# A change to a kernel

A Trainium2 kernel in raw Bass for eight cores. Each change is traced through the code before it is run; then its result is given, and at the end why.

## The inputs

From the reference program:

~~~python
D_MODEL = 2048
BATCH = 16
SEQ = 256
DEPTH = 1
DEC_BATCH = 4
DEC_SEQ = 2048
PAST_LEN = 256
GRID_W = 64
ATT_HEAD_DIM = 64
V_HEAD_DIM = 2 * ATT_HEAD_DIM
ATT_WIDTH = D_MODEL // 2
N_ATT_HEADS = ATT_WIDTH // V_HEAD_DIM
QK_WIDTH = N_ATT_HEADS * 2 * ATT_HEAD_DIM
SGU_WIDTH = D_MODEL // 2
SGU_GROUP_DIM = 128
N_SGU_GROUPS = SGU_WIDTH // SGU_GROUP_DIM
CHUNK = 128
MIX_WIDTH = ATT_WIDTH + SGU_WIDTH
IN_WIDTH = 2 * QK_WIDTH + ATT_WIDTH + 2 * SGU_WIDTH
D_FF = 4 * D_MODEL
Q_BLOCK = 128
ROPE_BASE = 10000.0
EPS = 1e-6
kernel_name = "hybrid_diffattn_sgu_dit_step"
def setup_inputs(seed: int = 0) -> dict:
    key = jax.random.key(seed)
    ks = jax.random.split(key, 24)
    f32 = jnp.float32
    nrm = lambda k, s, sc: jax.random.normal(k, s, f32) * sc
    L, D = DEPTH, D_MODEL
    return {
        "x_prompt": nrm(ks[0], (BATCH, SEQ, D), 1.0),
        "x_sample": nrm(ks[1], (DEC_BATCH, DEC_SEQ, D), 1.0),
        "cache_k": nrm(ks[2], (DEC_BATCH, L, PAST_LEN, N_ATT_HEADS, 2, ATT_HEAD_DIM), 1.0),
        "cache_v": nrm(ks[3], (DEC_BATCH, L, PAST_LEN, N_ATT_HEADS, V_HEAD_DIM), 1.0),
        "c": nrm(ks[4], (DEC_BATCH, D), 1.0),
        "c_ctx": nrm(ks[5], (D,), 1.0),
        "w_ada": nrm(ks[6], (L, D, 6 * D), 0.5 * D ** -0.5),
        "b_ada": nrm(ks[7], (L, 6 * D), 0.02),
        "norm1_w": 1.0 + nrm(ks[8], (L, D), 0.02),
        "norm2_w": 1.0 + nrm(ks[9], (L, D), 0.02),
        "w_in": nrm(ks[10], (L, D, IN_WIDTH), D ** -0.5),
        "q_norm_w": 1.0 + nrm(ks[11], (L, ATT_HEAD_DIM), 0.02),
        "k_norm_w": 1.0 + nrm(ks[12], (L, ATT_HEAD_DIM), 0.02),
        "lambda_q1": nrm(ks[13], (L, ATT_HEAD_DIM), 0.1),
        "lambda_k1": nrm(ks[14], (L, ATT_HEAD_DIM), 0.1),
        "lambda_q2": nrm(ks[15], (L, ATT_HEAD_DIM), 0.1),
        "lambda_k2": nrm(ks[16], (L, ATT_HEAD_DIM), 0.1),
        "subln_w": 1.0 + nrm(ks[17], (L, V_HEAD_DIM), 0.02),
        "sgu_norm_w": 1.0 + nrm(ks[18], (L, SGU_WIDTH), 0.02),
        "w_s": nrm(ks[19], (L, N_SGU_GROUPS, CHUNK, CHUNK), CHUNK ** -0.5),
        "b_s": 1.0 + nrm(ks[20], (L, N_SGU_GROUPS, CHUNK), 0.01),
        "w_o": nrm(ks[21], (L, MIX_WIDTH, D), MIX_WIDTH ** -0.5),
        "w_ff1": nrm(ks[22], (L, D, D_FF), D ** -0.5),
        "w_ff2": nrm(ks[23], (L, D_FF, D), D_FF ** -0.5),
    }
~~~

## The kernel

This version passes the check below. Parts that the changes do not touch are left out, as marked.

~~~python
import math
from contextlib import ExitStack
import numpy as np
import concourse.bass as bass
import concourse.mybir as mybir
from concourse.bass_utils import run_bass_kernel_spmd
F32 = mybir.dt.float32
BF16 = mybir.dt.bfloat16
AF = mybir.ActivationFunctionType
ALU = mybir.AluOpType
D = 2048
NCORES = 8
EPS = 1e-6
LAM_INIT = 0.8 - 0.6 * math.exp(-0.3 * 0)
NTOK = 1536
NALL = 2560
NKEY = 2816
HALF = 768
class _Node:
    __slots__ = ("eng", "signal", "dma")
class Sched:
    def __init__(self, nc, es):
# ... lines 23 to 25 left out
        self.esem = {e: es.enter_context(nc.semaphore("c_" + e)) for e in self.eng}
# ... lines 27 to 32 left out
    def _wait(self, eng, sem_name, sem, val):
        if self.waited[eng].get(sem_name, 0) >= val:
            return
        self.eng[eng].wait_ge(sem, val)
        self.waited[eng][sem_name] = val
    def add(self, eng, fn, reads=(), writes=(), key=None):
# ... lines 39 to 53 left out
        ins = fn(self.eng[eng])
# ... lines 55 to 57 left out
        if key is not None:
            name = "d_" + str(key)
            if name not in self.dsem:
                self.dsem[name] = self.es.enter_context(self.nc.semaphore(name))
# ... lines 62 to 75 left out
    def fence(self):
        out = []
        for f in self.eng:
            if self.cnt[f] > 0:
                nd = _Node()
                nd.eng, nd.dma, nd.signal = f, False, ("c_" + f, self.esem[f], self.cnt[f])
                out.append(nd)
        for name, sem in self.dsem.items():
            nd = _Node()
            nd.eng, nd.dma, nd.signal = "sp", True, (name, sem, 16 * self.dcnt[name])
            out.append(nd)
        return out
    def nodes(self, keys):
        out = {}
        for k in keys:
            w = self.last_w.get(k)
            if w is not None:
                out[id(w)] = w
            for nd in self.readers.get(k, ()):
                out[id(nd)] = nd
        return list(out.values())
    def seed(self, keys, nodes):
        for k in keys:
            self.readers[k] = list(nodes)
    def barrier(self, engines=("pe", "act", "dve", "pool", "sp")):
        for e in engines:
            for f in self.eng:
                if self.cnt[f] > 0:
                    self._wait(e, "c_" + f, self.esem[f], self.cnt[f])
            for name, sem in self.dsem.items():
                self._wait(e, name, sem, 16 * self.dcnt[name])
        self.last_w = {}
        self.readers = {}
class Bump:
    def __init__(self, t, off, end):
        self.t, self.off, self.end = t, off, end
    def take(self, n, dt=BF16):
        w = n * (2 if dt == F32 else 1)
        assert self.off + w <= self.end, (self.off, w, self.end)
        ap = self.t[:, self.off:self.off + w]
        self.off += w
        return ap.bitcast(F32) if dt == F32 else ap
class Ring:
    def __init__(self, name, tiles):
        self.name = name
        self.tiles = tiles
        self.i = 0
    def next(self):
        j = self.i % len(self.tiles)
        self.i += 1
        return self.tiles[j], (self.name, j)
def build_program():
    nc = bass.Bass("TRN2", target_bir_lowering=False)
    def din(name, shape):
        return nc.dram_tensor(name, list(shape), F32, kind="ExternalInput").ap()
    def dout(name, shape):
        return nc.dram_tensor(name, list(shape), F32, kind="ExternalOutput").ap()
# ... lines 133 to 143 left out
    gsc = nc.dram_tensor("gate_rows", [4, D], F32)
    def flat(t):
        return t.rearrange("p k n -> p (k n)")
    def xrows(tt):
        if tt < 4:
            return xp[tt * 128:(tt + 1) * 128, :]
        return xs[(tt - 4) * 128:(tt - 3) * 128, :]
    def yrows(tt):
        if tt < 4:
            return yp[tt * 128:(tt + 1) * 128, :]
        return ys[(tt - 4) * 128:(tt - 3) * 128, :]
    top = ExitStack()
    _body(nc, top, locals())
    return nc
def _body(nc, top, L):
    globals().update({k: v for k, v in L.items() if k not in ("nc", "top")})
    with top:
        S = Sched(nc, top)
        A = S.add
        def sbt(es, name, shape, dt=F32):
            return es.enter_context(nc.sbuf_tensor(name, list(shape), dt))
        def pst(es, name, shape, dt=F32):
            return es.enter_context(nc.psum_tensor(name, list(shape), dt))
        pg = Ring("pg", [pst(top, "pg%d" % i, [128, 512]) for i in range(2)])
        pS = Ring("pS", [pst(top, "pS%d" % i, [128, 512]) for i in range(2)])
        pO = [pst(top, "pO%d" % i, [128, 512]) for i in range(2)]
        pTf = [pst(top, "pT%d" % i, [128, 512]) for i in range(2)]
        pTb = [t[:].bitcast(BF16) for t in pTf]
        pT = Ring("pT", pTb)
        p6_tiles = [pg.tiles[0], pg.tiles[1], pS.tiles[0], pS.tiles[1], pO[0], pO[1]]
        p6_names = [("pg", 0), ("pg", 1), ("pS", 0), ("pS", 1), ("pO", 0), ("pO", 1)]
        p6_i = [0]
        def p6_next():
            j = p6_i[0] % 6
            p6_i[0] += 1
            return p6_tiles[j], p6_names[j]
        identb = sbt(top, "identb", [128, 128], BF16)
        identf = sbt(top, "identf", [128, 128])
        bones = sbt(top, "bones", [128, 128], BF16)
        perm = sbt(top, "perm", [128, 128], BF16)
        epsc = sbt(top, "epsc", [128, 1])
        A1 = sbt(top, "A1", [128, 16, 2]); S1 = sbt(top, "S1", [128, 16, 2])
        A2 = sbt(top, "A2", [128, 16, 2]); S2 = sbt(top, "S2", [128, 16, 2])
        scT = sbt(top, "scT", [128, 16, 2], BF16)
        nw2_t = sbt(top, "nw2_t", [128, 16])
        attT = sbt(top, "attT", [128, 8, NTOK], BF16)
        shr = sbt(top, "shr", [128, 16384], BF16)
        def sguT_ap(g, c0, n):
            return shr[:, g * NTOK + c0:g * NTOK + c0 + n]
        qkw_t = sbt(top, "qkw_t", [128, 2])
        neglam = sbt(top, "neglam", [128, 1])
        subw = sbt(top, "subw", [128, 128])
        st_a = Ring("st_a", [sbt(top, "st_a%d" % i, [128, 8]) for i in range(4)])
        st_b = Ring("st_b", [sbt(top, "st_b%d" % i, [128, 8]) for i in range(4)])
        A("pool", lambda e: e.dma_start(out=identb[:], in_=c_ident), writes=["identb"], key="identb")
        A("sp", lambda e: e.dma_start(out=identf[:], in_=c_ident), writes=["identf"], key="identf")
# ... lines 200 to 206 left out
        with ExitStack() as p0:
            lam_t = sbt(p0, "lam_t", [128, 256]); lam_p = sbt(p0, "lam_p", [128, 128]); lam_s = sbt(p0, "lam_s", [128, 4])
            A("sp", lambda e: e.dma_start(out=lam_t[:], in_=lamv), writes=["lam_t"], key="lam_t")
            for j in range(2):
# ... lines 211 to 213 left out
                A("dve", lambda e, j=j: e.reduce_sum(out=lam_s[:, j:j + 1], in_=lam_p[:, j * 64:(j + 1) * 64], axis=mybir.AxisListType.X),
                  reads=[("lam_p", j)], writes=[("lam_s", j)])
                A("act", lambda e, j=j: e.activation(out=lam_s[:, 2 + j:3 + j], in_=lam_s[:, j:j + 1], func=AF.Exp),
                  reads=[("lam_s", j)], writes=[("lam_e", j)])
            A("dve", lambda e: e.tensor_tensor(out=neglam[:], in0=lam_s[:, 3:4], in1=lam_s[:, 2:3], op=ALU.subtract),
# ... lines 219 to 234 left out
                def mm(e, wt=wt, pt=pt):
                    for kc in range(16):
                        ins = e.matmul(pt[0:2, :], lhsT=scT[:, kc, :], rhs=wt[:, kc, :], start=(kc == 0), stop=(kc == 15))
                    return ins
# ... lines 239 to 244 left out
                def tr(e, pt=pt, chunk=chunk):
                    for kc in range(16):
                        c0 = chunk * D + kc * 128
                        ins = e.transpose(pt[:, kc * 2:kc * 2 + 2], mod[0:2, c0:c0 + 128], identf[0:2, 0:2])
                    return ins
# ... lines 250 to 256 left out
        MODC = [("modc", i) for i in range(2)]
# ... lines 258 to 267 left out
        def norm_tr(xn, xnr, Acol, Scol, r, dst, dst_res, col0):
            for q in range(2):
                pt, pr = pT.next()
                def tr(e, pt=pt, q=q):
                    for j in range(8):
                        kc = q * 8 + j
                        ins = e.transpose(pt[:, j * 128:(j + 1) * 128], xn[:, kc * 128:(kc + 1) * 128], identb[:])
                    return ins
                A("pe", tr, reads=[xnr, "identb"], writes=[pr])
                for j in range(8):
                    kc = q * 8 + j
                    if q == 0:
                        A("act", lambda e, pt=pt, j=j, kc=kc: e.activation(out=dst(kc, col0, 128), in_=pt[:, j * 128:(j + 1) * 128], func=AF.Identity,
                                                                          bias=Scol[:, kc, r:r + 1], scale=Acol[:, kc, r:r + 1]),
                          reads=[pr] + MODC, writes=[(dst_res, kc)])
                    else:
                        A("dve", lambda e, pt=pt, j=j, kc=kc: e.tensor_scalar(out=dst(kc, col0, 128), in0=pt[:, j * 128:(j + 1) * 128],
                                                                             scalar1=Acol[:, kc, r:r + 1], scalar2=Scol[:, kc, r:r + 1],
                                                                             op0=ALU.mult, op1=ALU.add),
                          reads=[pr] + MODC, writes=[(dst_res, kc)])
        with ExitStack() as pf:
            hT_own = sbt(pf, "hT_own", [128, 16, NTOK], BF16)
            def hTs(kc, c0, n):
                if c0 < NTOK:
                    return hT_own[:, kc, c0:c0 + n]
                return shr[:, kc * 1024 + (c0 - NTOK):kc * 1024 + (c0 - NTOK) + n]
            with ExitStack() as pn:
                xt_ring = Ring("xt", [sbt(pn, "xt%d" % i, [128, D]) for i in range(2)])
                xn_ring = Ring("xn", [sbt(pn, "xn%d" % i, [128, D], BF16) for i in range(2)])
                prev = None
                for tt in range(20):
# ... lines 299 to 301 left out
                    if prev is not None:
                        norm_tr(prev[0], prev[1], A1, S1, 0 if prev[2] < 4 else 1, hTs, ("hT", prev[2]), prev[2] * 128)
                    prev = cur
                norm_tr(prev[0], prev[1], A1, S1, 1, hTs, ("hT", prev[2]), prev[2] * 128)
                S.barrier()
            ARENA = 50700
            arena = sbt(pf, "arena", [128, ARENA], BF16)
            if True:
                ar = Bump(arena, 0, ARENA)
                def tk3(a_, b_, dt=BF16):
                    return ar.take(a_ * b_, dt).rearrange("p (a b) -> p a b", b=b_)
                wsm = Ring("wsm", [tk3(16, 128) for i in range(5)])
                W_END = ar.off
                cosT = ar.take(2048); sinT = ar.take(2048)
                A("pool", lambda e: e.dma_start(out=cosT[:], in_=c_cos), writes=["cosT"], key="cosT")
                A("pool", lambda e: e.dma_start(out=sinT[:], in_=c_sin), writes=["sinT"], key="sinT")
                qz = [tk3(2, NTOK) for p in range(2)]
                kT = [ar.take(NKEY) for p in range(2)]
                vv = [tk3(22, 130) for p in range(2)]
                ckb = Ring("ckb", [tk3(2, 128) for i in range(2)])
                wa2 = Ring("wa2", [tk3(16, 128) for i in range(2)])
                mch = Ring("mch", [ar.take(128, F32)[0:2, :] for i in range(2)])
                badaT_t = ar.take(64, F32)
                tf = Ring("tf", [ar.take(512, F32) for i in range(4)])
                tb_ring = Ring("tbf", [ar.take(512) for i in range(4)])
                PT_ring = Ring("PT", [ar.take(512) for i in range(4)])
                o_raw = [tk3(4, 130, F32) for c in range(2)]
                a0_b = [tk3(2, 128, F32) for b in range(2)]
                o_b = [tk3(2, 128, F32) for b in range(2)]
                on_b = [tk3(2, 128) for b in range(2)]
                A("sp", lambda e: e.dma_start(out=badaT_t[:], in_=badaT), writes=["badaT_t"], key="badaT_t")
                for p in range(2):
                    A("dve", lambda e, p=p: e.memset(qz[p][64:128, 0, :], 0.0), writes=[("qpad", p, 0)])
                    A("dve", lambda e, p=p: e.memset(qz[p][0:64, 1, :], 0.0), writes=[("qpad", p, 1)])
                    A("dve", lambda e, p=p: e.memset(vv[p][:, :, 128:130], 1.0), writes=[("vones", p)])
                s_ring = Ring("pS", [pS.tiles[0], pS.tiles[1]])
                pj_tiles = [pg.tiles[0], pg.tiles[1], pTf[1]]
                pj_names = [("pg", 0), ("pg", 1), ("pT", 1)]
                pj_i = [0]
                pm, pmb, pmr = pTf[0], pTb[0], ("pT", 0)
                def pj_next():
                    j = pj_i[0] % 3
                    pj_i[0] += 1
                    return pj_tiles[j], pj_names[j]
                class Posts:
                    def __init__(self):
                        self.t = 0
                        self.q = []
                        self.n = 0
                    def post(self, delay, fn):
                        self.q.append((self.t + delay, self.n, fn))
                        self.n += 1
                    def tick(self):
                        self.t += 1
                        while True:
                            due = [x for x in self.q if x[0] <= self.t]
                            if not due:
                                return
                            x = min(due)
                            self.q.remove(x)
                            x[2]()
                    def flush(self):
                        while self.q:
                            self.tick()
                FP = Posts()
                MP = Posts()
                pm_held = [None]
                def pm_free():
                    fn, pm_held[0] = pm_held[0], None
                    if fn is not None:
                        fn()
                def pm_use(emit, consume):
                    pm_free()
                    emit()
                    pm_held[0] = consume
                    FP.post(1, lambda: pm_free() if pm_held[0] is consume else None)
                wslab = {}
                def w_dma(h, kind):
                    wt, wr = wsm.next()
                    row = {"q": 0, "k": 8, "v": 16}[kind] + h
                    A("pool", lambda e: e.dma_start(out=flat(wt[:]), in_=w_in[row, :, :]), writes=[wr], key=wr)
                    wslab[(h, kind)] = (wt, wr)
                def c_dma(h):
                    kt, kr = ckb.next()
                    A("pool", lambda e: e.dma_start(out=kt[:], in_=ck[:, h * 128:(h + 1) * 128].rearrange("(t p) n -> p t n", p=128)), writes=[kr], key=kr)
                    wslab[(h, "c")] = (kt, kr)
                ada_slots = {}
                ada_i = [0]
                def ada_dma(k):
                    wt, wr = wa2.next()
                    A("pool", lambda e: e.dma_start(out=flat(wt[:]), in_=w_adaB[k, :, :]), writes=[wr], key=wr)
                    ada_slots[k] = (wt, wr)
                def ada_unit():
                    k = ada_i[0]
                    if k >= 64:
                        return
                    ada_i[0] += 1
                    ci, j = k // 16, k % 16
                    wt, wr = ada_slots.pop(k)
                    if ci < 2:
                        dst = S2 if ci == 0 else A2
                        def mm(e):
                            for kc in range(16):
                                ins = e.matmul(pm[:, 0:2], lhsT=wt[:, kc, :], rhs=scT[:, kc, :], start=(kc == 0), stop=(kc == 15))
                            return ins
                        pm_use(lambda: A("pe", mm, reads=[wr, "scT"], writes=[pmr]),
                               lambda: A("dve", lambda e: e.tensor_tensor(out=dst[:, j, :], in0=pm[:, 0:2], in1=badaT_t[:, ci * 32 + 2 * j:ci * 32 + 2 * j + 2], op=ALU.add),
                                         reads=[pmr, "badaT_t"], writes=[("modc2", ci, j)]))
                        if k == 31:
                            def fin():
                                for r in range(2):
                                    A("dve", lambda e, r=r: e.scalar_tensor_tensor(out=A2[:, :, r], in0=A2[:, :, r], scalar=1.0, in1=nw2_t[:], op0=ALU.add, op1=ALU.mult),
                                      reads=[("modc2", 1, jj) for jj in range(16)] + ["nw2_t"], writes=[("modc2", 1, jj) for jj in range(16)])
                            FP.post(2, fin)
                    else:
                        gi = ci - 2
                        mt, mr = mch.next()
                        A("sp", lambda e: e.dma_start(out=mt[:], in_=badaG[gi, :, j * 128:(j + 1) * 128]), writes=[mr], key=mr)
                        def mm(e):
                            for kc in range(16):
                                ins = e.matmul(pm[0:2, 0:128], lhsT=scT[:, kc, :], rhs=wt[:, kc, :], start=(kc == 0), stop=(kc == 15))
                            return ins
                        def fin():
                            A("dve", lambda e: e.tensor_tensor(out=mt[:], in0=pm[0:2, 0:128], in1=mt[:], op=ALU.add), reads=[pmr, mr], writes=[mr])
                            A("sp", lambda e: e.dma_start(out=gsc[2 * gi:2 * gi + 2, j * 128:(j + 1) * 128], in_=mt[:]), reads=[mr], writes=[("gsc", gi, j)], key=("gsc", k % 2))
                        pm_use(lambda: A("pe", mm, reads=[wr, "scT"], writes=[pmr]), fin)
                    if k + 2 < 64:
                        FP.post(2, lambda: ada_dma(k + 2))
                def blk_chain(h, kind, tb, pt, pr):
                    p = h % 2
                    wcol = 0 if kind == "q" else 1
                    c0 = tb * 512
                    st = {}
                    def c1():
                        sq, sqr = tb_ring.next()
                        A("act", lambda e: e.activation(out=sq[:], in_=pt[:], func=AF.Square), reads=[pr], writes=[sqr])
                        st["sq"] = (sq, sqr)
                    def c2():
                        sq, sqr = st["sq"]
                        pm_use(lambda: A("pe", lambda e: e.matmul(pm[:], lhsT=bones[:], rhs=sq[:], start=True, stop=True), reads=[sqr, "bones"], writes=[pmr]), c3)
                    def c3():
                        rs, rsr = tf.next()
                        A("act", lambda e: e.activation(out=rs[:], in_=pm[:], func=AF.Ln, bias=epsc[:, 0:1], scale=1.0), reads=[pmr, "epsc"], writes=[rsr])
                        A("act", lambda e: e.activation(out=rs[:], in_=rs[:], func=AF.Exp, scale=-0.5), reads=[rsr], writes=[rsr])
                        st["rs"] = (rs, rsr)
                    def c4():
                        rs, rsr = st["rs"]
                        zt, zr = tf.next() if tb == 0 else tb_ring.next()
                        A("dve", lambda e: e.scalar_tensor_tensor(out=zt[:], in0=pt[:], scalar=qkw_t[:, wcol:wcol + 1], in1=rs[:], op0=ALU.mult, op1=ALU.mult),
                          reads=[pr, rsr, "qkw"], writes=[zr])
                        st["z"] = (zt, zr)
                    def c5():
                        zt, zr = st["z"]
                        if tb == 0:
                            if kind == "q":
                                for c in range(2):
                                    A("act", lambda e, c=c: e.activation(out=qz[p][64 * c:64 * c + 64, c, 0:512], in_=zt[64 * c:64 * c + 64, :], func=AF.Copy),
                                      reads=[zr], writes=[("q", p, c, 0)])
                            else:
                                A("dve", lambda e: e.tensor_copy(out=kT[p][:, 0:512], in_=zt[:]), reads=[zr], writes=[("kT", p, 0)])
                                def tr(e):
                                    for j in range(4):
                                        ins = e.transpose(pm[:, j * 128:(j + 1) * 128], zt[:, j * 128:(j + 1) * 128], identf[:])
                                    return ins
                                pm_use(lambda: A("pe", tr, reads=[zr, "identf"], writes=[pmr]), c7)
                            return
                        A("pe", lambda e: e.matmul(pt[:], lhsT=perm[:], rhs=zt[:], start=True, stop=True), reads=[zr, "perm"], writes=[pr])
                        t1, t1r = tf.next()
                        r0 = (tb - 1) * 512
                        A("pool", lambda e: e.tensor_tensor(out=t1[:], in0=zt[:], in1=cosT[:, r0:r0 + 512], op=ALU.mult), reads=[zr, "cosT"], writes=[t1r])
                        st["t1"] = (t1, t1r)
                    def c7():
                        so, sor = tf.next()
                        A("act", lambda e: e.activation(out=so[:], in_=pm[:], func=AF.Copy), reads=[pmr], writes=[sor])
                        A("sp", lambda e: e.dma_start(out=sk[:, h * 128:(h + 1) * 128].rearrange("(t p) n -> p t n", p=128), in_=so[:].rearrange("p (t n) -> p t n", n=128)),
                          reads=[sor], key=sor)
                    def c6():
                        if tb == 0:
                            return
                        t1, t1r = st["t1"]
                        t2, t2r = tf.next()
                        r0 = (tb - 1) * 512
                        A("dve", lambda e: e.tensor_tensor(out=t2[:], in0=pt[:], in1=sinT[:, r0:r0 + 512], op=ALU.mult), reads=[pr, "sinT"], writes=[t2r])
                        if kind == "k":
                            A("dve", lambda e: e.tensor_tensor(out=kT[p][:, c0:c0 + 512], in0=t1[:], in1=t2[:], op=ALU.add), reads=[t1r, t2r], writes=[("kT", p, tb)])
                        else:
                            for c in range(2):
                                A("dve", lambda e, c=c: e.tensor_tensor(out=qz[p][64 * c:64 * c + 64, c, c0:c0 + 512], in0=t1[64 * c:64 * c + 64, :], in1=t2[64 * c:64 * c + 64, :],
                                                                        op=ALU.add), reads=[t1r, t2r], writes=[("q", p, c, tb)])
                    for d, fn in ((1, c1), (2, c2), (4, c4), (5, c5), (6, c6)):
                        FP.post(d, fn)
                def fill(h):
                    p = h % 2
                    def tick():
                        FP.tick()
                    def blk(kind, tb):
                        wt, wr = wslab[(h, kind)]
                        pt, pr = pj_next()
                        for u in range(4):
                            tick()
                            def mm(e, u=u):
                                for kc in range(4 * u, 4 * u + 4):
                                    ins = e.matmul(pt[:], lhsT=wt[:, kc, :], rhs=hTs(kc, tb * 512, 512), start=(kc == 0), stop=(kc == 15))
                                return ins
                            A("pe", mm, reads=[wr] + [("hT", tb * 4 + j) for j in range(4)], writes=[pr])
                            if u == 3:
                                blk_chain(h, kind, tb, pt, pr)
                            yield
                    def vgrp(tb):
                        wt, wr = wslab[(h, "v")]
                        pt, pr = pj_next()
                        for u in range(4):
                            tick()
                            def mm(e, u=u):
                                for kc in range(16):
                                    ins = e.matmul(pt[:, u * 128:(u + 1) * 128], lhsT=hTs(kc, tb * 512 + u * 128, 128), rhs=wt[:, kc, :], start=(kc == 0), stop=(kc == 15))
                                return ins
                            A("pe", mm, reads=[wr] + [("hT", tb * 4 + u)], writes=[pr])
                            if u == 3:
                                def ev():
                                    A("act", lambda e: e.activation(out=vv[p][:, tb * 4:tb * 4 + 4, 0:128], in_=pt[:].rearrange("p (t n) -> p t n", n=128), func=AF.Copy),
                                      reads=[pr], writes=[("vv", p, tb)])
                                    if tb == 0:
                                        so, sor = tf.next()
                                        A("act", lambda e: e.activation(out=so[:], in_=pt[:], func=AF.Copy), reads=[pr], writes=[sor])
                                        A("sp", lambda e: e.dma_start(out=sv[:, h * 128:(h + 1) * 128].rearrange("(t p) n -> p t n", p=128), in_=so[:].rearrange("p (t n) -> p t n", n=128)),
                                          reads=[sor], key=sor)
                                FP.post(1, ev)
                            yield
                    def cache():
                        tick()
                        kt, kr = wslab[(h, "c")]
                        def tr(e):
                            for j in range(2):
                                ins = e.transpose(pmb[:, j * 128:(j + 1) * 128], kt[:, j, :], identb[:])
                            return ins
                        pm_use(lambda: A("pe", tr, reads=[kr, "identb"], writes=[pmr]),
                               lambda: A("dve", lambda e: e.tensor_copy(out=kT[p][:, NALL:NKEY], in_=pmb[:, 0:256]), reads=[pmr], writes=[("kT", p, 5)]))
                        yield
                    def ada(n):
                        if h == 0:
                            return
                        for _ in range(n):
                            tick()
                            ada_unit()
                            yield
                    A("pool", lambda e: e.dma_start(out=vv[p][:, 20:22, 0:128], in_=cv[:, h * 128:(h + 1) * 128].rearrange("(t p) n -> p t n", p=128)),
                      writes=[("vv", p, 5)], key=("cvv", p))
                    yield from blk("k", 1)
                    yield from ada(1)
# ... lines 552 to 566 left out
                    yield from ada(1)
                    yield from vgrp(3)
                    yield from blk("k", 3)
                    yield from ada(1)
                    yield from vgrp(4)
                    yield from blk("k", 4)
                    if h + 1 < 8:
                        FP.post(3, lambda: w_dma(h + 1, "v"))
                    yield from ada(1)
                    yield from blk("q", 0)
                    yield from ada(1)
                    FP.flush()
                FILL_UNITS = 4 * 13 + 1 + 8
                LATK = list(range(4, 22))
                BLOCKS = [(512, LATK), (768, LATK), (0, [0, 1]), (1024, LATK), (256, [2, 3]), (1280, LATK)]
                steps = [(h, q0, kt, ki, len(keys)) for h in range(8) for (q0, keys) in BLOCKS for ki, kt in enumerate(keys)]
                fills = {h: fill(h) for h in range(8)}
                filled = [0] * 9
                def pull(h):
                    if h >= 8 or filled[h] < 0:
                        return False
                    try:
                        next(fills[h])
                        filled[h] += 1
                        return True
                    except StopIteration:
                        filled[h] = -1
                        return False
                def drain(h):
                    while pull(h):
                        pass
                s_of = {}
                def s_mm(si):
                    if si >= len(steps):
                        return
                    h, q0, kt, ki, n = steps[si]
                    if filled[h] >= 0:
                        drain(h)
                    p = h % 2
                    ps_, psr = s_ring.next()
                    A("pe", lambda e: e.matmul(ps_[:], lhsT=kT[p][:, kt * 128:(kt + 1) * 128], rhs=qz[p][:, :, q0:q0 + 256], start=True, stop=True),
                      reads=[("kT", p, kt // 4)] + [x for c in range(2) for x in (("qpad", p, c), ("q", p, c, q0 // 512))], writes=[psr])
                    s_of[si] = (ps_, psr)
                pO_res = [("pO", 0), ("pO", 1)]
                fin_i = [0]
                fin_busy = [False, False]
                def finish(h, q0):
                    z = fin_i[0] % 2
                    fin_i[0] += 1
                    if fin_busy[z]:
                        MP.flush()
                    fin_busy[z] = True
                    sb_, sbr = st_b.next()
                    sc_, scr = st_a.next()
                    orw, a0_t, o_t, on_t = o_raw[z], a0_b[z], o_b[z], on_b[z]
                    for b in range(2):
                        A("dve", lambda e, b=b: e.tensor_copy(out=orw[:, 2 * b:2 * b + 2, 0:129], in_=pO[b][:, 0:260].rearrange("p (a b) -> p a b", b=130)[:, :, 0:129]),
                          reads=[pO_res[b]], writes=[("oraw", z, b)])
                    ORAW = [("oraw", z, b) for b in range(2)]
                    def f1():
                        A("dve", lambda e: e.reciprocal(out=sb_[:, 0:4], in_=orw[:, :, 128]), reads=ORAW, writes=[sbr])
                        odd = sb_[:, 0:4].rearrange("p (a b) -> p a b", b=2)[:, :, 1]
                        A("dve", lambda e: e.tensor_scalar(out=odd, in0=odd, scalar1=neglam[:, 0:1], scalar2=None, op0=ALU.mult),
                          reads=[sbr, "neglam"], writes=[sbr])
                    def f2():
                        for b in range(2):
                            A("dve", lambda e, b=b: e.tensor_scalar(out=a0_t[:, b, :], in0=orw[:, 2 * b, 0:128], scalar1=sb_[:, 2 * b:2 * b + 1], scalar2=None, op0=ALU.mult),
                              reads=ORAW + [sbr], writes=[("a0", z, b)])
                        for b in range(2):
                            A("dve", lambda e, b=b: e.scalar_tensor_tensor(out=o_t[:, b, :], in0=orw[:, 2 * b + 1, 0:128], scalar=sb_[:, 2 * b + 1:2 * b + 2], in1=a0_t[:, b, :],
                                                                           op0=ALU.mult, op1=ALU.add),
                              reads=ORAW + [sbr, ("a0", z, b)], writes=[("o_t", z, b)])
                    def f3():
                        A("dve", lambda e: e.tensor_tensor(out=a0_t, in0=o_t, in1=o_t, op=ALU.mult),
                          reads=[("o_t", z, b) for b in range(2)], writes=[("a0", z, b) for b in range(2)])
                        A("dve", lambda e: e.reduce_sum(out=sc_[:, 0:2], in_=a0_t, axis=mybir.AxisListType.X), reads=[("a0", z, b) for b in range(2)], writes=[scr])
                    def f4():
                        A("act", lambda e: e.activation(out=sc_[:, 4:6], in_=sc_[:, 0:2], func=AF.Ln, bias=epsc[:, 0:1], scale=1.0 / 128), reads=[scr, "epsc"], writes=[scr])
                        A("act", lambda e: e.activation(out=sc_[:, 4:6], in_=sc_[:, 4:6], func=AF.Exp, scale=-0.5), reads=[scr], writes=[scr])
                    def f5():
                        for b in range(2):
                            A("dve", lambda e, b=b: e.scalar_tensor_tensor(out=on_t[:, b, :], in0=o_t[:, b, :], scalar=sc_[:, 4 + b:5 + b], in1=subw[:], op0=ALU.mult, op1=ALU.mult),
                              reads=[("o_t", z, b), scr, "subw"], writes=[("on_t", z, b)])
                    def f6():
                        def tr(e):
                            for b in range(2):
                                ins = e.transpose(pmb[:, b * 128:(b + 1) * 128], on_t[:, b, :], identb[:])
                            return ins
                        A("pe", tr, reads=[("on_t", z, b) for b in range(2)] + ["identb"], writes=[pmr])
                    def f7():
                        A("dve", lambda e: e.tensor_copy(out=attT[:, h, q0:q0 + 256], in_=pmb[:, 0:256]), reads=[pmr], writes=[("attT", h, q0)])
                    def f8():
                        fin_busy[z] = False
                        pm_use(f6, f7)
                    for d, fn in ((1, f1), (2, f2), (3, f3), (4, f4), (6, f5), (8, f8)):
                        MP.post(d, fn)
                for kd in ("k", "q", "v"):
                    w_dma(0, kd)
                c_dma(0)
                ada_dma(0)
                ada_dma(1)
                drain(0)
                s_mm(0)
                s_mm(1)
                NS = len(steps) // 8
                for si, (h, q0, kt, ki, n) in enumerate(steps):
                    p = h % 2
                    MP.tick()
                    ps_, psr = s_of.pop(si)
                    P, Pr = PT_ring.next()
                    A("act", lambda e, ps_=ps_, P=P: e.activation(out=P[:], in_=ps_[:], func=AF.Exp, scale=0.125), reads=[psr], writes=[Pr])
                    want = ((si % NS) + 1) * FILL_UNITS // (NS - 3)
                    if h + 1 < 8 and ki == 0:
                        want = max(want, filled[h + 1] + 1)
                    while h + 1 < 8 and 0 <= filled[h + 1] < want:
                        if not pull(h + 1):
                            break
                    if h == 7:
                        FP.tick()
                        if si % 8 == 3:
                            ada_unit()
                    s_mm(si + 2)
                    for b in range(2):
                        def av(e, P=P, b=b, kt=kt, ki=ki, p=p, n=n):
                            for c in range(2):
                                ins = e.matmul(pO[b][:, c * 130:c * 130 + 129], lhsT=P[:, c * 256 + b * 128:c * 256 + b * 128 + 128], rhs=vv[p][:, kt, 0:129],
                                               start=(ki == 0 and c == 0), stop=(ki == n - 1), skip_group_check=True)
                            return ins
                        A("pe", av, reads=[Pr, ("vones", p), ("vv", p, kt // 4)], writes=[pO_res[b]])
                    if ki == n - 1:
                        finish(h, q0)
                MP.flush()
                FP.flush()
                while ada_i[0] < 64:
                    ada_unit()
                    FP.flush()
            MODC2 = [("modc2", ci, j) for ci in range(2) for j in range(16)]
            f1 = S.fence()
            tl = Bump(arena, W_END, ARENA)
            wbt = [tl.take(4096) for _ in range(2)]
            R2 = tl.off
            wg = [tl.take(4096) for _ in range(4)]
            gg_ring = Ring("gg", [tl.take(1024, F32) for _ in range(2)])
            gn_ring = Ring("gn", [tl.take(1024) for _ in range(3)])
            sgw = tl.take(1024, F32)
            wsb = tl.take(1024)
            bsb = tl.take(1024, F32)
            mt_ring = Ring("mt", [tl.take(512, F32) for _ in range(3)])
            S.seed([("wg", i) for i in range(4)] + [("gg", i) for i in range(2)] + [("gn", i) for i in range(3)] + ["sgw", "wsb", "bsb"]
                   + [("mt", i) for i in range(3)] + [("wb", 0), ("wb", 1)], f1)
            wb = Ring("wb", [wbt[0], wbt[1], shr[:, 12288:16384]])
            def wcol(wt, kc, c0, n):
                return wt[:, kc * 256 + c0:kc * 256 + c0 + n]
            pend_w = []
            def w_load(src):
                wt, wr = wb.next()
                A("pool", lambda e: e.dma_start(out=wt, in_=src), writes=[wr], key=wr)
                pend_w.append((wt, wr))
            w_order = []
            for half in range(2):
# ... lines 727 to 730 left out
            def w_more():
                if w_pos[0] < len(w_order):
                    w_load(w_order[w_pos[0]])
                    w_pos[0] += 1
            hT_oth = [("hT", t) for t in range(12, 20)]
            S.seed([("sguT", q, tt) for q in range(2) for tt in range(12)] + [("wb", 2)], S.nodes(hT_oth))
            sg3 = shr[:, 0:12288].rearrange("p (g t) -> p g t", t=NTOK)
            def u_dma(gi):
                wt, wr = wsm.next()
                A("pool", lambda e: e.dma_start(out=flat(wt), in_=w_in[24 + gi, :, :]), writes=[wr], key=wr)
                return wt, wr
# ... lines 742 to 747 left out
            for gi in range(8):
                wu, wur = us[gi]
                for tb in range(3):
                    pt, pr = p6_next()
                    def mm(e, pt=pt, wu=wu, tb=tb):
                        for kc in range(16):
                            ins = e.matmul(pt[:], lhsT=wu[:, kc, :], rhs=hTs(kc, tb * 512, 512), start=(kc == 0), stop=(kc == 15))
                        return ins
                    A("pe", mm, reads=[wur] + [("hT", tb * 4 + j) for j in range(4)], writes=[pr])
# ... lines 757 to 776 left out
                    def mm(e, pt=pt, nb=nb):
                        for kc in range(16):
                            ins = e.matmul(pt[:], lhsT=hTs(kc, tt * 128, 128), rhs=wgv[:, 2 * nb:2 * nb + 2, kc, :], start=(kc == 0), stop=(kc == 15))
                        return ins
# ... lines 781 to 784 left out
                def post():
                    A("dve", lambda e: e.tensor_tensor(out=sa[:, 3:4], in0=sa[:, 0:1], in1=sa[:, 1:2], op=ALU.add), reads=[sar], writes=[sar])
                    A("dve", lambda e: e.tensor_scalar(out=sa[:, 3:4], in0=sa[:, 3:4], scalar1=1.0 / 1024, scalar2=None, op0=ALU.mult), reads=[sar], writes=[sar])
                    A("dve", lambda e: e.tensor_tensor(out=sa[:, 4:5], in0=sa[:, 3:4], in1=sa[:, 3:4], op=ALU.mult), reads=[sar], writes=[sar])
                    A("dve", lambda e: e.scalar_tensor_tensor(out=sa[:, 5:6], in0=sa[:, 2:3], scalar=1.0 / 1024, in1=sa[:, 4:5], op0=ALU.mult, op1=ALU.subtract),
                      reads=[sar], writes=[sar])
                    A("act", lambda e: e.activation(out=sa[:, 6:7], in_=sa[:, 5:6], func=AF.Sqrt, bias=epsc[:, 0:1], scale=1.0), reads=[sar, "epsc"], writes=[sar])
                    A("dve", lambda e: e.reciprocal(out=sa[:, 6:7], in_=sa[:, 6:7]), reads=[sar], writes=[sar])
                    A("dve", lambda e: e.tensor_scalar(out=gg, in0=gg, scalar1=sa[:, 3:4], scalar2=sa[:, 6:7], op0=ALU.subtract, op1=ALU.mult), reads=[ggr, sar], writes=[ggr])
                    A("dve", lambda e: e.tensor_tensor(out=gn, in0=gg, in1=sgw, op=ALU.mult), reads=[ggr, "sgw"], writes=[gnr])
# ... lines 795 to 797 left out
                        def mx(e, pm_=pm_, q=q):
                            for j in range(4):
                                g = q * 4 + j
                                ins = e.matmul(pm_[:, j * 128:(j + 1) * 128], lhsT=gn[:, g * 128:(g + 1) * 128], rhs=wsb[:, g * 128:(g + 1) * 128], start=True, stop=True)
                            return ins
# ... lines 803 to 829 left out
            def ytile(half, nb):
                c = slice(nb * 256, nb * 256 + 256)
                if half == 0:
                    return [(yp[:, c], 0, 4), (ys[0:256, c], 4, 2)]
                return [(ys[256:1024, c], 0, 6)]
            def xtile(nb):
                return xs[256:1024, nb * 256:nb * 256 + 256]
            def rows(ap):
                return ap.rearrange("(t p) n -> p t n", p=128)
# ... lines 839 to 843 left out
            def fused_add(pt, pr, ti, nb, gi, r):
                tmp, tmr = tmp_ring.next()
                c = slice(nb * 256, nb * 256 + 256)
                A("dve", lambda e: e.tensor_tensor(out=tmp, in0=pt[:, 0:256], in1=gates[gi * 2 + r][:, c], op=ALU.mult), reads=[pr, ("gates", gi * 2 + r)], writes=[tmr])
                A("dve", lambda e: e.tensor_tensor(out=acc[:, ti, c], in0=acc[:, ti, c], in1=tmp, op=ALU.add), reads=[tmr, ("acc", ti, nb)], writes=[("acc", ti, nb)])
            for half in range(2):
# ... lines 850 to 856 left out
                        def mm(e, pt=pt, wt=wt, tt=tt):
                            for kc in range(16):
                                lt = attT[:, kc, tt * 128:(tt + 1) * 128] if kc < 8 else sguT_ap(kc - 8, tt * 128, 128)
                                ins = e.matmul(pt[:, 0:256], lhsT=lt, rhs=wcol(wt, kc, 0, 256), start=(kc == 0), stop=(kc == 15))
                            return ins
# ... lines 862 to 884 left out
                        def tr(e, pt=pt, q=q):
                            for j in range(8):
                                kc = q * 8 + j
                                ins = e.transpose(pt[:, j * 128:(j + 1) * 128], xn[:, kc * 128:(kc + 1) * 128], identb[:])
                            return ins
# ... lines 890 to 918 left out
                for rd in range(4):
                    for fb in range(8):
                        wt, wr = pend_w.pop(0)
                        for (fj, c0, cn) in ((0, 0, 512), (1, 0, 512), (0, 512, 256), (1, 512, 256)):
                            fc = fb * 2 + fj
                            pt, pr = p6_next()
                            def mm(e, pt=pt, wt=wt, fj=fj, c0=c0, cn=cn):
                                for kc in range(16):
                                    ins = e.matmul(pt[:, 0:cn], lhsT=wcol(wt, kc, fj * 128, 128), rhs=h2T[:, kc, c0:c0 + cn], start=(kc == 0), stop=(kc == 15))
                                return ins
# ... lines 929 to 940 left out
                            def mm(e, pt=pt, wt=wt, ti=ti):
                                for fc in range(16):
                                    ins = e.matmul(pt[:, 0:256], lhsT=aT[:, fc, ti * 128:(ti + 1) * 128], rhs=wcol(wt, fc, 0, 256), start=(fc == 0), stop=(fc == 15))
                                return ins
# ... lines 945 to 956 left out
def _rope_tables(order):
    n_freq = 16
    freqs = (10000.0 ** (-np.arange(n_freq, dtype=np.float32) / n_freq)).astype(np.float32)
    r = (order // 64).astype(np.float32)
    col = (order % 64).astype(np.float32)
    ang_r = r[:, None] * freqs
    ang_c = col[:, None] * freqs
    ang = np.concatenate([ang_r, ang_r, ang_c, ang_c], axis=-1)
    cos = np.cos(ang).astype(np.float32).T
    sin = np.sin(ang).astype(np.float32).T
    return np.ascontiguousarray(np.concatenate([cos, cos], 0)), np.ascontiguousarray(np.concatenate([sin, sin], 0))
# ... lines 968 to 979 left out
_NC_CACHE = {}
def kernel(x_prompt, x_sample, cache_k, cache_v, c, c_ctx, w_ada, b_ada, norm1_w, norm2_w, w_in,
# ... lines 982 to 987 left out
    def slabs(w, n):
        k, c = w.shape
        return np.ascontiguousarray(w.reshape(16, 128, c // n, n).transpose(2, 1, 0, 3).reshape(c // n, 128, 16 * n))
    wa_, wi_, w2_, ba_ = f(w_ada)[0], f(w_in)[0], f(w_ff2)[0], f(b_ada)[0]
    shared = {
# ... lines 993 to 996 left out
        "qkw": np.ascontiguousarray(np.stack([np.tile(f(q_norm_w)[0], 2), np.tile(f(k_norm_w)[0], 2)], axis=1)),
# ... lines 998 to 1040 left out
~~~

## The check

Each version is built for the chip and then run in the instruction-level simulator with its race detector on. The run must end, and the outputs must be finite and agree with the reference within bounds. A version can fail by a data race, a semaphore race, a deadlock, NaN or inf, wrong values, a read of memory that it has not written, or a refusal by the build. The simulator fills memory that was never written with NaN and refuses most reads of bytes that still belong to an earlier tile.

## Change 1, to the kernel above

~~~diff
--- before.py
+++ after.py
@@ -315,7 +315,7 @@
                 cosT = ar.take(2048); sinT = ar.take(2048)
                 A("pool", lambda e: e.dma_start(out=cosT[:], in_=c_cos), writes=["cosT"], key="cosT")
                 A("pool", lambda e: e.dma_start(out=sinT[:], in_=c_sin), writes=["sinT"], key="sinT")
-                qz = [tk3(2, NTOK) for p in range(2)]
+                qz = [ar.take(NTOK) for p in range(2)]
                 kT = [ar.take(NKEY) for p in range(2)]
                 vv = [tk3(22, 130) for p in range(2)]
                 ckb = Ring("ckb", [tk3(2, 128) for i in range(2)])
@@ -331,10 +331,7 @@
                 on_b = [tk3(2, 128) for b in range(2)]
                 A("sp", lambda e: e.dma_start(out=badaT_t[:], in_=badaT), writes=["badaT_t"], key="badaT_t")
                 for p in range(2):
-                    A("dve", lambda e, p=p: e.memset(qz[p][64:128, 0, :], 0.0), writes=[("qpad", p, 0)])
-                    A("dve", lambda e, p=p: e.memset(qz[p][0:64, 1, :], 0.0), writes=[("qpad", p, 1)])
                     A("dve", lambda e, p=p: e.memset(vv[p][:, :, 128:130], 1.0), writes=[("vones", p)])
-                s_ring = Ring("pS", [pS.tiles[0], pS.tiles[1]])
                 pj_tiles = [pg.tiles[0], pg.tiles[1], pTf[1]]
                 pj_names = [("pg", 0), ("pg", 1), ("pT", 1)]
                 pj_i = [0]
@@ -454,9 +451,7 @@
                         zt, zr = st["z"]
                         if tb == 0:
                             if kind == "q":
-                                for c in range(2):
-                                    A("act", lambda e, c=c: e.activation(out=qz[p][64 * c:64 * c + 64, c, 0:512], in_=zt[64 * c:64 * c + 64, :], func=AF.Copy),
-                                      reads=[zr], writes=[("q", p, c, 0)])
+                                A("act", lambda e: e.activation(out=qz[p][:, 0:512], in_=zt[:], func=AF.Copy), reads=[zr], writes=[("q", p, 0)])
                             else:
                                 A("dve", lambda e: e.tensor_copy(out=kT[p][:, 0:512], in_=zt[:]), reads=[zr], writes=[("kT", p, 0)])
                                 def tr(e):
@@ -485,9 +480,7 @@
                         if kind == "k":
                             A("dve", lambda e: e.tensor_tensor(out=kT[p][:, c0:c0 + 512], in0=t1[:], in1=t2[:], op=ALU.add), reads=[t1r, t2r], writes=[("kT", p, tb)])
                         else:
-                            for c in range(2):
-                                A("dve", lambda e, c=c: e.tensor_tensor(out=qz[p][64 * c:64 * c + 64, c, c0:c0 + 512], in0=t1[64 * c:64 * c + 64, :], in1=t2[64 * c:64 * c + 64, :],
-                                                                        op=ALU.add), reads=[t1r, t2r], writes=[("q", p, c, tb)])
+                            A("dve", lambda e: e.tensor_tensor(out=qz[p][:, c0:c0 + 512], in0=t1[:], in1=t2[:], op=ALU.add), reads=[t1r, t2r], writes=[("q", p, tb)])
                     for d, fn in ((1, c1), (2, c2), (4, c4), (5, c5), (6, c6)):
                         FP.post(d, fn)
                 def fill(h):
@@ -579,7 +572,7 @@
                 FILL_UNITS = 4 * 13 + 1 + 8
                 LATK = list(range(4, 22))
                 BLOCKS = [(512, LATK), (768, LATK), (0, [0, 1]), (1024, LATK), (256, [2, 3]), (1280, LATK)]
-                steps = [(h, q0, kt, ki, len(keys)) for h in range(8) for (q0, keys) in BLOCKS for ki, kt in enumerate(keys)]
+                steps = [(h, q0, keys[2 * ki], ki, len(keys) // 2) for h in range(8) for (q0, keys) in BLOCKS for ki in range(len(keys) // 2)]
                 fills = {h: fill(h) for h in range(8)}
                 filled = [0] * 9
                 def pull(h):
@@ -603,10 +596,18 @@
                     if filled[h] >= 0:
                         drain(h)
                     p = h % 2
-                    ps_, psr = s_ring.next()
-                    A("pe", lambda e: e.matmul(ps_[:], lhsT=kT[p][:, kt * 128:(kt + 1) * 128], rhs=qz[p][:, :, q0:q0 + 256], start=True, stop=True),
-                      reads=[("kT", p, kt // 4)] + [x for c in range(2) for x in (("qpad", p, c), ("q", p, c, q0 // 512))], writes=[psr])
-                    s_of[si] = (ps_, psr)
+                    if h == 7 and si % 2 == 1:
+                        bk, bkr = [pg.tiles[0], pg.tiles[1]], [("pg", 0), ("pg", 1)]
+                    else:
+                        bk, bkr = [pS.tiles[0], pS.tiles[1]], [("pS", 0), ("pS", 1)]
+                    def fn(e):
+                        for j in range(2):
+                            for c in range(2):
+                                ins = e.matmul(bk[c][:, j * 256:j * 256 + 256], lhsT=kT[p][64 * c:64 * c + 64, (kt + j) * 128:(kt + j) * 128 + 128],
+                                               rhs=qz[p][64 * c:64 * c + 64, q0:q0 + 256], start=True, stop=True)
+                        return ins
+                    A("pe", fn, reads=[("kT", p, (kt + j) // 4) for j in range(2)] + [("q", p, q0 // 512)], writes=bkr)
+                    s_of[si] = (bk, bkr)
                 pO_res = [("pO", 0), ("pO", 1)]
                 fin_i = [0]
                 fin_busy = [False, False]
@@ -667,32 +668,36 @@
                 ada_dma(1)
                 drain(0)
                 s_mm(0)
-                s_mm(1)
                 NS = len(steps) // 8
                 for si, (h, q0, kt, ki, n) in enumerate(steps):
                     p = h % 2
                     MP.tick()
-                    ps_, psr = s_of.pop(si)
-                    P, Pr = PT_ring.next()
-                    A("act", lambda e, ps_=ps_, P=P: e.activation(out=P[:], in_=ps_[:], func=AF.Exp, scale=0.125), reads=[psr], writes=[Pr])
-                    want = ((si % NS) + 1) * FILL_UNITS // (NS - 3)
-                    if h + 1 < 8 and ki == 0:
+                    bk, bkr = s_of.pop(si)
+                    Ps = []
+                    for c in range(2):
+                        P, Pr = PT_ring.next()
+                        A("act", lambda e, t=bk[c], P=P: e.activation(out=P, in_=t[:], func=AF.Exp, scale=0.125), reads=[bkr[c]], writes=[Pr])
+                        Ps.append((P, Pr))
+                    want = ((si % NS) + 1) * FILL_UNITS // (NS - 2)
+                    if h + 1 < 8:
                         want = max(want, filled[h + 1] + 1)
                     while h + 1 < 8 and 0 <= filled[h + 1] < want:
                         if not pull(h + 1):
                             break
                     if h == 7:
                         FP.tick()
-                        if si % 8 == 3:
+                        if si % 4 == 2:
                             ada_unit()
-                    s_mm(si + 2)
+                    s_mm(si + 1)
+                    MP.tick()
                     for b in range(2):
-                        def av(e, P=P, b=b, kt=kt, ki=ki, p=p, n=n):
-                            for c in range(2):
-                                ins = e.matmul(pO[b][:, c * 130:c * 130 + 129], lhsT=P[:, c * 256 + b * 128:c * 256 + b * 128 + 128], rhs=vv[p][:, kt, 0:129],
-                                               start=(ki == 0 and c == 0), stop=(ki == n - 1), skip_group_check=True)
+                        def av(e, Ps=Ps, b=b, kt=kt, ki=ki, p=p, n=n):
+                            for j in range(2):
+                                for c in range(2):
+                                    ins = e.matmul(pO[b][:, c * 130:c * 130 + 129], lhsT=Ps[c][0][:, j * 256 + b * 128:j * 256 + b * 128 + 128], rhs=vv[p][:, kt + j, 0:129],
+                                                   start=(ki == 0 and c == 0 and j == 0), stop=(ki == n - 1 and j == 1), skip_group_check=True)
                             return ins
-                        A("pe", av, reads=[Pr, ("vones", p), ("vv", p, kt // 4)], writes=[pO_res[b]])
+                        A("pe", av, reads=[Ps[0][1], Ps[1][1], ("vones", p)] + [("vv", p, (kt + j) // 4) for j in range(2)], writes=[pO_res[b]])
                     if ki == n - 1:
                         finish(h, q0)
                 MP.flush()
~~~

### Trace

1. Hunks in order.
- `qz[p]` becomes [128, 1536] bf16, half the former size.
- The `qpad` memsets and `s_ring` go.
- `c5` and `c6` write q over all 128 partitions under `("q", p, tb)`.
- `steps` pairs key tiles: `kt = keys[2*ki]`, `n = len(keys)//2`.
- `s_mm` issues four K=64 matmuls into two banks, `pS0/pS1`, or `pg0/pg1` when `h == 7` and `si` is odd.
- Main loop: lookahead 1, two exps per step, a new `want`, ada at `si % 4 == 2`, a second `MP.tick()`, four matmuls per `av`.
The body of `add` and lines 552 to 566 of `fill` are left out; tracking is taken from the printed `reads`/`writes`.

2. `qz`. Arena use falls by 2 × 1536 elements. `c5` writes columns 0:512 as `("q", p, 0)`; `c6` writes `c0:c0+512` as `("q", p, tb)`. `s_mm` reads `("q", p, q0 // 512)`: q0 = 512, 768 give 1; 0, 256 give 0; 1024, 1280 give 2. Names agree, and `drain(h)` with its closing `FP.flush()` precedes the first read of a head. All 128 partitions are written, so no padding is read. The removed memsets carried only the `qpad` edges. `t1[:]` and `t2[:]` both start at partition 0.

3. Counts. Per head 9+9+1+9+1+9 = 38 steps, `NS` = 304/8 = 38. Block starts in a head: 0, 9, 18, 19, 28, 29. For `LATK`, `kt` runs 4, 6, …, 20; the last pair is 20, 21, columns 2560:2816 of `kT`, name `("kT", p, 5)`, and `vv` rows 20, 21 of 22. In bounds.

4. Score matmuls. For c = 1, `lhsT` and `rhs` both start at partition 64 with 64 rows, a legal row position; the output is 128 partitions × 256 fp32 columns inside one bank. Can two row tiles write one bank? The Trainium skill, PSUM — Partial Sum Buffer, forbids that at the same time. Here c = 0 always writes `bk[0]` and c = 1 `bk[1]`, so each bank has one row tile. The j = 1 `start=True` clears bits, not data, so the j = 0 columns survive for the exp.

5. Reuse of `pS`. In step si both exps are added first with `reads=[bkr[c]]`; `s_mm(si+1)` follows with `writes=bkr` and so waits on both. Exp of si+1 reads after that write. Emission order matches the dependencies, so no cycle arises. `PT_ring` has 4 slots, 2 per step: step si+2 overwrites the slots of si, whose `av` readers were added under `Ps[c][1]` earlier.

6. `pg` at head 7. Is a projection result still live in `pg0/pg1`? The first such use is si = 267, added during step 266. `s_mm(266)`, during step 265, ran `drain(7)` if needed. In fact `want` at `si % NS` = 36 is 37·61//36 = 62 > 61, so `pull` runs to `StopIteration` and `FP.flush()` emits every consumer. The names `("pg", 0/1)` equal `pj_names`, so the write waits on those readers. At head 7 `ada_unit` uses `pm`, not `pg`. Closed.

7. `av`. `Ps[c][0]` column `j*256 + b*128` holds key tile kt+j, map c, queries b·128…: the layout `s_mm` wrote. `start` is set only at ki = 0, j = 0, c = 0; it clears the bank's bits, c = 1 then overwrites its own columns 130:259, and j = 1 accumulates on both. With n = 1, `stop` falls on j = 1 for both c. Each c gets `stop` once, as before, and `skip_group_check=True` stays.

8. `pO` hand-over. `finish` adds its copies with `reads=[pO_res[b]]` at once; the next block's `av` has `writes=[pO_res[b]]` and waits.

9. `fin_busy`. Two MP ticks per step now. A `finish` at the end of step s posts `f8` at delay 8, which fires at the second tick of step s+4. In-head finishes are at 8, 17, 18, 27, 28, 37 with z = 0, 1, 0, 1, 0, 1. At 18, z = 0 was freed at 12. At 27, z = 1 was freed at 21. At 28, z = 0 was freed at 22. No buffer is taken while busy, and `MP.flush()` guards the case anyway. `st_a`/`st_b` have 4 slots.

10. The shared bank `pm`. `pm_use` calls `pm_free()` first, so a held consumer is always added before the next writer. The danger is a delayed consumer, whose reader runs on a fixed FP delay. `f8` at the second tick holds `f7` until the next FP tick; nothing reads `attT` in this phase, and `MP.flush(); FP.flush()` end it.

11. Can `c4` run before `c3`? `c1` is at t+1, `c2` at t+2, `c3` through `pm_use` at t+3, `c4` at t+4. All count FP ticks, unchanged, and an MP `pm_use` only advances `c3`. `tb_ring` is taken only by FP events, `tf` also by the `c3` and `c7` that `pm_free` runs; `f8` can move `c3` or `c7` earlier within one tick interval. The passing version had the same freedom, but at other points, so the order is checked: `c3` posted by `c2` at tick t+2 would otherwise run at t+3 after items posted earlier. Moved ahead, it takes its `tf` slot before the t+3 items of other chains. Chains start at least 4 ticks apart. With back-to-back blocks, chain B's `c3` at t+7 follows A's `c6` at t+6; A's `c5` at t+5 meets B's `c1`. Only an `ev` or `c7` can share the tick, and swapping two adjacent takes among 4 slots leaves `rs` live one tick. No overwrite of a live slot is found.

12. Ada count. `fill` for h = 1…7 runs `FILL_UNITS`' 8 units each: 56. At head 7, si = 266…303 with `si % 4 == 2` gives 266, 270, …: ten calls, the first eight doing k = 56…63. Is `ada_slots.pop(k)` filled? `ada_dma(k+2)` is posted at delay 2 after unit k, and head 7 ticks FP once per step, so units 4 steps apart leave room; by the end of the last `fill` flush 56 and 57 are loaded. The `fin` consumer of unit k runs at delay 1, before `mch` or `wa2` comes round.

13. Extra pulls. `want = max(want, filled+1)` now pulls at least one unit each step; `pull` returns False once `filled` is −1, where `0 <= filled` also stops the loop. Fill of h+1 writes parity 1−p. With lookahead 1, all `s_mm` and `av` of head h−1 were added before step 0 of head h, and `s_mm` of head h+1 drains first. At head end, `filled[h+1]` = −1 by step 36, so no drain adds work.

14. Weighing. No printed line yields a race, a cycle, a stale read or a wrong index. The riskiest new accesses are the row-tiled score matmuls, closed by `bk[c]` giving each row tile its own bank, and the head-7 writes into `pg`, closed by `writes=bkr` on names shared with `pj_names` after the flush of `fill(7)`. A remaining possibility is a ring-order effect from the shifted `f8`. The forecast is a pass.

Verdict before the run: it passes the check (chance of passing: 80 in 100).

### Result

The version passed the check. It also gave the right result on a Trainium2 chip.

## Why change 1 passed

A near version failed with a data race:

~~~text
PsumBankConflict: PSUM bank conflict (core 0): Activation READ(pSS) and the earlier PE WRITE(pSS) both use PSUM bank 2, partitions 0-31, and nothing orders them: the earlier instruction is PE instruction #951 and engine Activation is only synchronized with PE instructions through #950.
Prior Instruction I-2383 :  PE Matmult out=[dt.float32@pSS_set+256:[[1024, 128], [1, 256]]] in=[dt.bfloat16@arena_set+14848:[[50700, 64], [1, 256]], dt.bfloat16@arena_set+18048:[[50700, 64], [1, 128]]] start_tensor_calc=True stop_tensor_calc=True tile_size=(64, 128) tile_position=(0, 0) 
[cut]
~~~

From that version to this one (the hunks that bear on the fault; 2 others are left out):

~~~diff
--- before.py
+++ after.py
@@ -166,6 +166,5 @@
             return es.enter_context(nc.psum_tensor(name, list(shape), dt))
         pg = Ring("pg", [pst(top, "pg%d" % i, [128, 512]) for i in range(2)])
-        pSS = pst(top, "pSS", [128, 1024])
-        pS = Ring("pS", [pSS[:, i * 512:(i + 1) * 512] for i in range(2)])
+        pS = Ring("pS", [pst(top, "pS%d" % i, [128, 512]) for i in range(2)])
         pO = [pst(top, "pO%d" % i, [128, 512]) for i in range(2)]
         pTf = [pst(top, "pT%d" % i, [128, 512]) for i in range(2)]
@@ -334,5 +333,4 @@
                 for p in range(2):
                     A("dve", lambda e, p=p: e.memset(vv[p][:, :, 128:130], 1.0), writes=[("vones", p)])
-                s_ring = Ring("pSh", [pSS[:].rearrange("p (c n) -> p c n", c=2)[:, :, i * 256:(i + 1) * 256] for i in range(2)])
                 pj_tiles = [pg.tiles[0], pg.tiles[1], pTf[1]]
                 pj_names = [("pg", 0), ("pg", 1), ("pT", 1)]
@@ -599,11 +597,16 @@
                         drain(h)
                     p = h % 2
-                    ps_, psr = s_ring.next()
+                    if h == 7 and si % 2 == 1:
+                        bk, bkr = [pg.tiles[0], pg.tiles[1]], [("pg", 0), ("pg", 1)]
+                    else:
+                        bk, bkr = [pS.tiles[0], pS.tiles[1]], [("pS", 0), ("pS", 1)]
                     def fn(e):
-                        for c in range(2):
-                            ins = e.matmul(ps_[:, c, :], lhsT=kT[p][64 * c:64 * c + 64, kt * 128:(kt + 1) * 128], rhs=qz[p][64 * c:64 * c + 64, q0:q0 + 256], start=True, stop=True)
+                        for j in range(2):
+                            for c in range(2):
+                                ins = e.matmul(bk[c][:, j * 256:j * 256 + 256], lhsT=kT[p][64 * c:64 * c + 64, (kt + j) * 128:(kt + j) * 128 + 128],
+                                               rhs=qz[p][64 * c:64 * c + 64, q0:q0 + 256], start=True, stop=True)
                         return ins
-                    A("pe", fn, reads=[("kT", p, kt // 4), ("q", p, q0 // 512)], writes=[psr])
-                    s_of[si] = (ps_, psr)
+                    A("pe", fn, reads=[("kT", p, (kt + j) // 4) for j in range(2)] + [("q", p, q0 // 512)], writes=bkr)
+                    s_of[si] = (bk, bkr)
                 pO_res = [("pO", 0), ("pO", 1)]
                 fin_i = [0]
@@ -666,14 +669,16 @@
                 drain(0)
                 s_mm(0)
-                s_mm(1)
                 NS = len(steps) // 8
                 for si, (h, q0, kt, ki, n) in enumerate(steps):
                     p = h % 2
                     MP.tick()
-                    ps_, psr = s_of.pop(si)
-                    P, Pr = PT_ring.next()
-                    A("act", lambda e, ps_=ps_, P=P: e.activation(out=P.rearrange("p (c n) -> p c n", c=2), in_=ps_, func=AF.Exp, scale=0.125), reads=[psr], writes=[Pr])
-                    want = ((si % NS) + 1) * FILL_UNITS // (NS - 3)
-                    if h + 1 < 8 and ki == 0:
+                    bk, bkr = s_of.pop(si)
+                    Ps = []
+                    for c in range(2):
+                        P, Pr = PT_ring.next()
+                        A("act", lambda e, t=bk[c], P=P: e.activation(out=P, in_=t[:], func=AF.Exp, scale=0.125), reads=[bkr[c]], writes=[Pr])
+                        Ps.append((P, Pr))
+                    want = ((si % NS) + 1) * FILL_UNITS // (NS - 2)
+                    if h + 1 < 8:
                         want = max(want, filled[h + 1] + 1)
                     while h + 1 < 8 and 0 <= filled[h + 1] < want:
@@ -682,14 +687,16 @@
                     if h == 7:
                         FP.tick()
-                        if si % 8 == 3:
+                        if si % 4 == 2:
                             ada_unit()
-                    s_mm(si + 2)
+                    s_mm(si + 1)
+                    MP.tick()
                     for b in range(2):
-                        def av(e, P=P, b=b, kt=kt, ki=ki, p=p, n=n):
-                            for c in range(2):
-                                ins = e.matmul(pO[b][:, c * 130:c * 130 + 129], lhsT=P[:, c * 256 + b * 128:c * 256 + b * 128 + 128], rhs=vv[p][:, kt, 0:129],
-                                               start=(ki == 0 and c == 0), stop=(ki == n - 1), skip_group_check=True)
+                        def av(e, Ps=Ps, b=b, kt=kt, ki=ki, p=p, n=n):
+                            for j in range(2):
+                                for c in range(2):
+                                    ins = e.matmul(pO[b][:, c * 130:c * 130 + 129], lhsT=Ps[c][0][:, j * 256 + b * 128:j * 256 + b * 128 + 128], rhs=vv[p][:, kt + j, 0:129],
+                                                   start=(ki == 0 and c == 0 and j == 0), stop=(ki == n - 1 and j == 1), skip_group_check=True)
                             return ins
-                        A("pe", av, reads=[Pr, ("vones", p), ("vv", p, kt // 4)], writes=[pO_res[b]])
+                        A("pe", av, reads=[Ps[0][1], Ps[1][1], ("vones", p)] + [("vv", p, (kt + j) // 4) for j in range(2)], writes=[pO_res[b]])
                     if ki == n - 1:
                         finish(h, q0)
~~~

The weak place is the PSUM bank that ScalarE reads while TensorE writes the next scores. The Trainium skill, PSUM — Partial Sum Buffer, gives the rule: two engines on one bank and quadrant collide even on disjoint columns. The message agrees with it.

The near version cut `pSS` into `s_ring` slots of 256 columns. Each slot lay in both banks under its own `"pSh"` name, so the exp reading one slot never waited for the look-ahead write of the other slot, which was added before it.

The operands identify the write I-2383:
- `qz[0]` starts at 5·2048 + 4096 = 14336, so 14848 is q0 = 512.
- `kT[0]` starts at 17408, so 18048 is kt = 5.
- `pSS_set+256` is slot 1.

That is the c = 0 matmul of a block's second step, likely `s_mm(1)`. The reader is likely the exp of step 0, which is synchronized only through #950.

In this version each name covers a whole [128, 512] bank. Both key tiles enter `bk[c]` in one `A("pe", fn, ..., writes=bkr)`, and the exps carry `reads=[bkr[c]]`. `s_mm(si + 1)` is added after them, so it waits on both. Within head 7 it writes the other pair, whose readers were added earlier: the exps of the step before or, at the first use of `pg`, the consumers of the projections, since `pj_names` shares the `pg` names. The near version on a chip: not run.

The trace in hindsight. Step 5 decided it: `writes=bkr` is added after `reads=[bkr[c]]`. It did not state that this works because each name covers a whole bank. Step 14 ranked row tiles and `pg` above this access, which is the one the near version broke. Steps 6, 12 and 13 took 61 pulls and 8 ada units per head from `FILL_UNITS`, and step 11 assumed the block order; part of `fill` is left out. Every wait edge of the trace rests on the unprinted body of `add`. The pass in the simulator and on the chip settles the doubt about ring order after the shifted `f8`, for these inputs.

To carry over. When score buffers in PSUM are re-cut in a kernel that tracks dependencies by name, check that no two names share a bank while one engine writes ahead and another reads. Then check that the look-ahead matmul is added after the readers of the banks it writes.
